# A change to a kernel

A Trainium2 kernel in raw Bass. Each change is traced through the code before it is run; then its result is given, and at the end why.

## The inputs

From the reference program:

~~~python
D_MODEL = 1024
BATCH = 1
SEQ = 512
DEPTH = 1
SB_HEADS = 8
SB_HEAD_DIM = 64
SB_WIDTH = SB_HEADS * SB_HEAD_DIM
SB_BLOCK = 128
GDN_HEADS = 4
GDN_HEAD_DIM = 128
GDN_WIDTH = GDN_HEADS * GDN_HEAD_DIM
GDN_CONV = 4
GDN_CHUNK = 64
D_MIX = SB_WIDTH + GDN_WIDTH
D_IN = 3 * SB_WIDTH + 4 * GDN_WIDTH + 2 * GDN_HEADS
PEER_HEADS = 8
PEER_NKEYS = 128
PEER_EXPERTS = PEER_NKEYS * PEER_NKEYS
PEER_DKEY = 256
PEER_HALF = PEER_DKEY // 2
PEER_TOPK = 16
PEER_TOKEN_BLOCK = 128
EPS = 1e-6
kernel_name = 'hybrid_stickbreak_gdn_peer'
_drawn_inputs = setup_inputs
def setup_inputs(seed: int = 0) -> dict:
    key = jax.random.key(seed)
    ks = jax.random.split(key, 17)
    f32 = jnp.float32
    L = DEPTH
    def nrm(k, shape, scale):
        return jax.random.normal(k, shape, f32) * scale
    def gain(k, shape):
        return 1.0 + 0.02 * jax.random.normal(k, shape, f32)
    dt = jnp.exp(jax.random.uniform(ks[8], (L, GDN_HEADS), f32, math.log(1e-3), math.log(1e-1)))
    return {
        'x': jax.random.normal(ks[0], (BATCH, SEQ, D_MODEL), f32),
        'norm1_g': gain(ks[1], (L, D_MODEL)),
        'w_in': nrm(ks[2], (L, D_MODEL, D_IN), D_MODEL ** -0.5),
        'sb_q_norm_g': gain(ks[3], (L, SB_HEAD_DIM)),
        'sb_k_norm_g': gain(ks[4], (L, SB_HEAD_DIM)),
        'sb_out_norm_g': gain(ks[5], (L, SB_HEAD_DIM)),
        'gdn_conv_w': nrm(ks[6], (L, GDN_CONV, 3 * GDN_WIDTH), GDN_CONV ** -0.5),
        'gdn_a_log': jnp.log(jax.random.uniform(ks[7], (L, GDN_HEADS), f32, 1.0, 16.0)),
        'gdn_dt_bias': dt + jnp.log(-jnp.expm1(-dt)),
        'gdn_out_norm_g': gain(ks[9], (L, GDN_HEAD_DIM)),
        'w_out': nrm(ks[10], (L, D_MIX, D_MODEL), D_MIX ** -0.5),
        'norm2_g': gain(ks[11], (L, D_MODEL)),
        'peer_w_q': nrm(ks[12], (L, D_MODEL, PEER_HEADS * PEER_DKEY), D_MODEL ** -0.5),
        'peer_keys1': nrm(ks[13], (L, PEER_HEADS, PEER_NKEYS, PEER_HALF), PEER_HALF ** -0.5),
        'peer_keys2': nrm(ks[14], (L, PEER_HEADS, PEER_NKEYS, PEER_HALF), PEER_HALF ** -0.5),
        'peer_u': nrm(ks[15], (L, PEER_EXPERTS, D_MODEL), D_MODEL ** -0.5),
        'peer_v': nrm(ks[16], (L, PEER_EXPERTS, D_MODEL), PEER_TOPK ** -0.5),
    }
def setup_inputs(seed=0):
    import zlib
    import numpy as np
    out = dict(_drawn_inputs(seed))
    spreads = {}
    factors = {'sb_q_norm_g': 5.552,
     'sb_k_norm_g': 6.448,
     'sb_out_norm_g': 3.399,
     'gdn_out_norm_g': 15.256,
     'norm2_g': 13.034}
    for name, (base, spread) in spreads.items():
        noise = np.random.default_rng([zlib.crc32(name.encode()), seed]).standard_normal(out[name].shape)
        drawn = base * np.exp(spread * noise) if base else spread * noise
        out[name] = __import__('jax').numpy.asarray(drawn.astype(out[name].dtype))
    for name, factor in factors.items():
        out[name] = (out[name] * factor).astype(out[name].dtype)
    return out
~~~

## The kernel

This version passes the check below. Parts that the changes do not touch are left out, as marked.

~~~python
import math
from contextlib import ExitStack
import concourse.bass as bass
from concourse import mybir
ALU = mybir.AluOpType
ACT = mybir.ActivationFunctionType
AX = mybir.AxisListType
F32 = mybir.dt.float32
I32 = mybir.dt.int32
U32 = mybir.dt.uint32
P = 128
D = 1024
T = 512
NT = T // P
DC = D // P
SBH, SBD = 8, 64
SBW = SBH * SBD
GH, GD = 4, 128
GW = GH * GD
CONV = 4
EPS = 1e-6
COL_GQ, COL_Z = 3 * SBW, 3 * SBW + 3 * GW
COL_AB = COL_Z + GW
PH, NKEYS, HALF, TOPK = 8, 128, 128, 16
NS = 2 * PH
SEL = PH * TOPK
# ... lines 27 to 30 left out
GT = 2
NG = NT // GT
TG = GT * P
BLOCK_COL = {"gq": COL_GQ, "gk": COL_GQ + GW, "gv": COL_GQ + 2 * GW, "z": COL_Z,
             "sq": 0, "sk": SBW, "sv": 2 * SBW}
CHANNELS = ("gq", "gk", "gv")
BLOCKS = [["gk", "gq", "gv", "z", "sk", "sq", "sv"], ["sk", "sq", "sv", "gk", "gq", "gv", "z"]]
WCOLS = 256
NBLK = 2 * len(BLOCKS[0])
NUNIT = 2 * NBLK
WRING = [3, 2]
AT_ONCE = [4, 2, 1, 1]
# ... lines 43 to 45 left out
UH = 2
UK = UH * TOPK
NQ = P // UK
UNITS = NT * PH // UH
# ... lines 50 to 56 stand in the diff
        out.append(m)
        want = len(extra) * (i + 1) // len(main)
        out += extra[j:want]
        j = want
    return out
# ... lines 62 to 68 left out
def recur(t):
    return [("nw", t, 0), ("vn", t, 0), ("os", t, 0), ("on", t, 0)]
def stick(tiles):
    steps = [(t, i) for t in tiles for i in range(SBH // AT_ONCE[t])]
    out = []
    for k in range(len(steps) + 2):
        if k < len(steps):
            out.append(("z",) + steps[k])
        if 1 <= k <= len(steps):
            out.append(("r",) + steps[k - 1])
        if k >= 2:
            out.append(("o",) + steps[k - 2])
    return out
def route(t):
    return [("h2T", t, 0), ("h2T", t, 1), ("q", t, 0), ("q", t, 1), ("s", t, 0), ("q", t, 2), ("s", t, 1),
            ("q", t, 3), ("s", t, 2), ("s", t, 3)]
def first_group():
    after = {0: [("ga", 0, 0)], 1: [("silu", 0, 0), ("ga", 0, 1)], 4: [("silu", 0, 3), ("ss", 0, 0)],
             5: [("silu", 0, 4), ("ga", 0, 2)], 8: [("silu", 0, 7), ("ss", 0, 1)],
             10: [("silu", 0, 9), ("qk", 0, 0), ("qk", 1, 0)], 13: [("mv", 0, 0)], 14: [("mv", 1, 0), ("mk", 0, 0)],
             15: [("mk", 1, 0)], 18: [("sn", 0, 1)], 19: [("sn", 1, 1)], 20: [("sback", 0, 1)],
             21: [("sback", 1, 1)], 22: [("sn", 0, 0)], 23: [("sn", 1, 0)], 24: [("sback", 0, 0)], 25: [("sback", 1, 0)]}
    head, late = [], []
    for u in range(NUNIT):
        at = head if u <= 5 else late
        at.append(("proj", 0, u))
        at += after[u] if u in after else [("silu", 0, u - 1)] if 1 <= u <= 12 else []
    chains = []
# ... lines 97 to 106 stand in the diff
             6: ("sn", 2, 0), 7: ("sn", 3, 0), 8: ("sback", 2, 0), 9: ("sback", 3, 0)}
    for u in range(12):
        out.append(("proj", 1, u))
        if u in norms:
            out.append(norms[u])
    out += stick([2, 3]) + [("osn", 2, 0), ("osn", 3, 0), ("ga", 1, 0)]
    for u in range(12, NUNIT):
        out.append(("proj", 1, u))
# ... lines 115 to 141 stand in the diff
    return at
def banks_of(step, turn):
    kind, t, i = step
    a, b = [(4, 5), (6, 7), (0, 1), (0, 1)][t]
    if kind in ("bc", "os") or kind == "y" and 1 <= i < NL - 1:
        return [a, b]
    if kind in ("kk", "x", "mk", "nw"):
        return [a]
    if kind in ("qk", "y", "mv", "vn"):
        return [b]
    if kind == "z":
        return [i % 2 + (0 if t < GT else 2)]
    if kind == "o":
        return [i % 2 + (2 if t < GT else 0)]
    if kind in ("h2T", "q", "s") or kind in ("mix", "wo") and t < GT:
        return [turn % 4]
    if kind in ("mix", "wo") or kind == "sback" and t >= GT:
        return [2 + turn % 2]
# ... lines 160 to 170 stand in the diff
    BEFORE, AT = first_group(), places()
    ORDER = BEFORE + [step for n in sorted(AT) for step in AT[n]]
    USE, filled_so_far, turn = {}, [0] * 8, 0
    for step in ORDER:
        got = banks_of(step, turn)
        for slot, b in enumerate(got):
# ... lines 177 to 183 left out
    with ExitStack() as ctx:
# ... lines 185 to 189 left out
        def at(kb, *shape):
            n = math.prod(shape)
            o = int(kb * KB)
            v = arena[:, o:o + n]
            if len(shape) == 2:
                v = v.rearrange("p (a b) -> p a b", a=shape[0])
            elif len(shape) == 3:
                v = v.rearrange("p (a b c) -> p a b c", a=shape[0], b=shape[1])
            return v
# ... lines 199 to 205 left out
        wab = at(187.5, DC, 2 * GH)
# ... lines 207 to 211 left out
        wbuf = [[at(24 + 8 * i, DC, WCOLS) for i in range(3)], [at(146 + 8 * i, DC, WCOLS) for i in range(2)]]
# ... lines 213 to 218 left out
        ztok = [at(170, GT, GW), at(174, GT, GW)]
        stage = {"sk": [at(142.25, GT, SBW), at(174, GT, SBW)], "sq": [at(146.25, GT, SBW), at(178, GT, SBW)]}
# ... lines 221 to 229 stand in the diff
            return [at(k, GH, P) for k in (i0, i1, i2, i2)]
        decT, kbT, AT_, TI, XW = (of_tiles(48 + 2 * i, 58 + 2 * i, 138 + 2 * i) for i in range(5))
        TT, qdT, attnT, kd, kbe, vb, nwT = (of_tiles(96 + 2 * i, 80 + 2 * i, 148 + 2 * i) for i in range(7))
        nv = of_tiles(110, 94, 182)
        og_sq = [at(k, GW) for k in (8, 12, 184, 184)]
# ... lines 235 to 241 stand in the diff
        UB, VB = 8, 8
        v_row = [at(16 + 4 * i, D) for i in range(VB)]
        u_row = [at(48 + 4 * i, D) for i in range(UB)]
        zrows = [at(80, UK * ZG), at(84.5, UK * ZG)]
        eid = [at(89 + 0.5 * i, SEL).bitcast(U32) for i in range(2)]
        gates = [at(90 + 0.5 * i, SEL) for i in range(2)]
# ... lines 248 to 257 left out
        g2b = at(106, D)
        qs = [at(110, NS, P), at(122, NS, P)]
        h2T = at(118, DC, P)
        iota = sb("iota", [P, TOPK])
        ident = sb("ident", [P, P])
# ... lines 263 to 272 left out
        st = sb("st", [P, 4, 32])
# ... lines 274 to 277 left out
        psum = ctx.enter_context(nc.psum_tensor("psum", [P, 8, 512], F32))
        bank = [psum[:, i] for i in range(8)]
# ... lines 280 to 282 left out
        w_block_in = [[sem(f"w{g}{i}_in") for i in range(WRING[g])] for g in range(NG)]
        x_in = [sem(f"x{t}_in") for t in range(NT)]
        res_in = [sem(f"res{t}_in") for t in range(NT)]
        bank_full = [sem(f"bank{b}_full") for b in range(8)]
        bank_read = [sem(f"bank{b}_read") for b in range(8)]
# ... lines 288 to 294 left out
        def filled(kind, t, i=0, slot=0):
            b, n = USE[kind, t, i, slot]
            return bank_full[b], n
        def read(kind, t, i=0, slot=0):
            b, n = USE[kind, t, i, slot]
            return bank_read[b], n
        def bank_for(kind, t, i=0, slot=0):
# ... lines 302 to 309 left out
        block = ctx.enter_context(nc.Block())
# ... lines 311 to 321 stand in the diff
                w_block(0, b)
            for b in range(WRING[0], NBLK):
                w_block(0, b)
                if b == WRING[0]:
                    sp.wait_ge(*filled("ht", 0, DC - 1))
# ... lines 327 to 350 stand in the diff
            for b in range(NBLK):
                w_block(1, b)
# ... lines 353 to 369 stand in the diff
                for q in range(NQ):
                    sp.dma_start(out_d[q * UK:(q + 1) * UK, i], xs[q::NQ, i]).then_inc(s["stored"], 16)
            sp.wait_ge(s["stored"], 16 * NQ * NT)
        @block.gpsimd
        def _(pool):
# ... lines 375 to 379 left out
            tri(ident[:], ones[:], ALU.is_equal, 0, 1, -1, 0.0).then_inc(s["ident_rdy"], 1)
# ... lines 381 to 411 left out
            def gather_u(i, c):
                n = i * SEL + c
                if c % TOPK == 0:
                    pool.wait_ge(s["eid_rdy"], i * PH + c // TOPK + 1)
# ... lines 416 to 429 left out
            pool.wait_ge(*filled("wo", 1, 1))
            for n in range(NT * SEL + UK):
                k, j = divmod(n, UK)
                if n < NT * SEL:
                    gather_u(*divmod(n, SEL))
                if n == UK // 2:
                    pool.wait_ge(s["h2p_rdy"], 1)
                    pool.wait_ge(*filled("h2T", 0, 1))
                    pool.memset(zrows[0], 0.0)
                    pool.memset(zrows[1], 0.0).then_inc(s["z_clear"], 1)
                if k == 1 and j == 0:
                    pool.wait_ge(*filled("q", 1, 3))
# ... lines 442 to 444 left out
        def _(pe):
# ... lines 446 to 450 left out
            def project(g, u):
                name, part, k = unit(g, u)
                slot, b = u // 2 % WRING[g], u // 2
                ps = claim("proj", g, u)
                if k == 0:
                    pe.wait_ge(w_block_in[g][slot], 16 * (b // WRING[g] + 1))
# ... lines 457 to 464 left out
                mm.then_inc(filled("proj", g, u)[0], 1)
            def gate_steps(g, i):
                if i == 0:
                    ps = claim("ga", g, 0)
                    pe.wait_ge(s["wab_in"], 16)
# ... lines 470 to 608 left out
            def step_(kind, t, i):
# ... lines 610 to 619 left out
                elif kind == "ss":
# ... lines 621 to 626 left out
                    mm.then_inc(filled("ss", t, i)[0], 1)
                elif kind == "sback":
# ... lines 629 to 633 left out
                    mm.then_inc(filled("sback", t, i)[0], 1)
                elif kind in ("z", "r", "o"):
                    attention(kind, t, i)
                elif kind == "mix":
# ... lines 638 to 640 left out
                    else:
                        pe.wait_ge(s["on_rdy"], t + 1)
# ... lines 643 to 645 left out
                    mm.then_inc(filled("mix", t, i)[0], 1)
                elif kind == "wo":
                    ps = claim("wo", t, i)
                    for a in range(2):
                        pe.wait_ge(*read("mix", t, a))
                    if i == 0:
                        pe.wait_ge(s["wout_in"], 16 * DC * (t // GT + 1))
                    for c in range(DC):
                        mm = pe.matmul(ps, mixT[t][:, c], w_out_s[t // GT][c][:, i * 512:(i + 1) * 512], start=c == 0, stop=c == DC - 1)
                    mm.then_inc(filled("wo", t, i)[0], 1)
                elif kind == "h2T":
                    ps = claim("h2T", t, i)
                    pe.wait_ge(s["h2_rdy"], t + 1)
                    for c in range(4):
                        mm = pe.transpose(ps[:, c * P:(c + 1) * P], h2[t][:, (4 * i + c) * P:(4 * i + c + 1) * P], ident[:])
                    mm.then_inc(filled("h2T", t, i)[0], 1)
                elif kind == "q":
                    ps = claim("q", t, i)
                    if i == 0:
                        pe.wait_ge(s["wq_in"], 16 * DC * (t // GT + 1))
                        for a in range(2):
                            pe.wait_ge(*read("h2T", t, a))
# ... lines 668 to 672 left out
                elif kind == "s":
                    ps = claim("s", t, i)
                    pe.wait_ge(*read("q", t, i))
                    pe.wait_ge(s["keys_in"], 16 * (t // GT + 1))
# ... lines 677 to 683 stand in the diff
                if j == 0:
                    if k % (SEL // UK) == 0:
# ... lines 686 to 690 left out
                        for half in range(2):
                            pe.wait_ge(*read("wo", i, half))
# ... lines 693 to 711 left out
            for n in range(NT * SEL + UK):
                for step in AT.get(n, []):
                    step_(*step)
                k, j = divmod(n, UK)
                if k >= 1 and j % NQ == NQ - 1:
                    rows(k - 1, j - NQ + 1)
# ... lines 718 to 724 stand in the diff
                    (ggc[:], gdn_out_norm_g[0].rearrange("(p o) -> p o", o=1))]
            for i, g in enumerate((sb_q_norm_g, sb_k_norm_g, sb_out_norm_g)):
                for half in range(2):
                    pars.append((sgc[half * SBD:(half + 1) * SBD, i:i + 1], g[0].rearrange("(p o) -> p o", o=1)))
            for dst, src in pars:
                act.dma_start(dst, src).then_inc(s["par_in"], 16)
            act.wait_ge(s["g1_in"], 16)
            def gate_steps(g, i):
# ... lines 733 to 738 stand in the diff
                    act.activation(gt2[:, tiles], gt2[:, tiles], ACT.Exp)
                    act.activation(gt3[:, tiles], ab[:, tiles, GH:], ACT.Exp, scale=-1.0)
                    act.drain()
# ... lines 742 to 747 stand in the diff
                    act.activation(ekd[:, tiles], sums[:, 1], ACT.Exp)
# ... lines 749 to 751 left out
            def projected(g, u):
                name, part, k = unit(g, u)
                ps = bank_for("proj", g, u)[:, 0:TG]
                act.wait_ge(*filled("proj", g, u))
                if name in CHANNELS:
# ... lines 757 to 759 left out
                    ins = act.copy(raw[g][n % 2][:, CONV - 1:], ps)
                elif name == "z":
                    ins = act.activation(ztok[g][:, k, part * WCOLS:(part + 1) * WCOLS], ps, ACT.Silu)
                else:
                    dst = sv[g] if name == "sv" else stage[name][g]
                    ins = act.copy(dst[:, k, part * WCOLS:(part + 1) * WCOLS], ps)
                ins.then_inc(read("proj", g, u)[0], 1)
            def silu(g, u):
                name, part, k = unit(g, u)
                n = UNITS_DONE.index(("proj", g, u))
                act.wait_ge(s["conv_done"], n + 1)
                dst = {"gk": gkT, "gq": gqT, "gv": gvT}[name][g][:, 2 * part + k]
                act.activation(dst, conv[g][n % 2], ACT.Silu).then_inc(s["silu_done"], 1)
            def attention(kind, t, i):
                n, g = STICKS.index((t, i)), t // GT
# ... lines 775 to 780 stand in the diff
                    act.activation(e, bank_for("z", t, i)[:, 0:width], ACT.Abs)
# ... lines 782 to 785 left out
                elif kind == "r":
# ... lines 787 to 789 left out
                    act.activation(wts[g][n % 2][:, 0:width], bank_for("z", t, i)[:, 0:width], ACT.Exp).then_inc(read("z", t, i)[0], 1)
# ... lines 791 to 795 left out
            def step_(kind, t, i):
# ... lines 797 to 809 left out
                elif kind == "ss":
                    act.drain()
                    if i:
                        act.wait_ge(*filled("ss", t, 0))
# ... lines 814 to 820 left out
                elif kind == "sback":
                    act.wait_ge(*filled("sback", t, i))
# ... lines 823 to 826 left out
                elif kind == "bc":
# ... lines 828 to 832 left out
                    for h in range(GH):
                        ins = act.activation(decT[t][:, h], decT[t][:, h], ACT.Exp, bias=ngc[:, t, h:h + 1])
                    ins.then_inc(s["dec_rdy"], 1)
                elif kind == "mk":
# ... lines 837 to 839 left out
                    for h in range(GH):
                        act.activation(kd[t][:, h], ps[:, h], ACT.Copy, scale=ekd[:, t, h:h + 1])
                        ins = act.activation(kbe[t][:, h], ps[:, h], ACT.Copy, scale=nbe[:, t, h:h + 1])
                    ins.then_inc(read("mk", t)[0], 1)
                elif kind == "mv":
                    act.wait_ge(s["gate_dve"], 3 * g + 2)
                    act.wait_ge(*filled("mv", t))
                    for h in range(GH):
                        ins = act.activation(vb[t][:, h], heads(bank_for("mv", t))[:, h], ACT.Copy, scale=beta[:, t, h:h + 1])
# ... lines 849 to 852 left out
                elif kind == "os":
# ... lines 854 to 857 left out
                    act.copy(og[g][:, t % GT], bank_for("os", t)).then_inc(read("os", t)[0], 1)
                elif kind == "osn":
# ... lines 860 to 862 left out
                    act.activation(osb_sq[t], osb[g][:, t % GT], ACT.Square).then_inc(s["osq_rdy"], 1)
                elif kind == "mix":
                    act.wait_ge(*filled("mix", t, i))
                    if t == 3 and i == 0:
                        act.wait_ge(*filled("wo", 2, 1))
                    gain = ggc[:] if i else sgc[:, 2:3]
                    act.activation(mixT[t][:, 4 * i:4 * i + 4], heads(bank_for("mix", t, i)), ACT.Copy, scale=gain
                                   ).then_inc(read("mix", t, i)[0], 1)
                elif kind == "h2T":
                    act.wait_ge(*filled("h2T", t, i))
                    if t and i == 0:
                        act.wait_ge(*filled("q", t - 1, 3))
                    act.copy(h2T[:, 4 * i:4 * i + 4], heads(bank_for("h2T", t, i))).then_inc(read("h2T", t, i)[0], 1)
                elif kind == "q":
                    act.wait_ge(*filled("q", t, i))
                    if t >= 2:
                        act.wait_ge(s["picked"], (t - 1) * PH)
                    act.copy(qs[t % 2][:, 4 * i:4 * i + 4], heads(bank_for("q", t, i))).then_inc(read("q", t, i)[0], 1)
                elif kind == "s":
                    act.wait_ge(*filled("s", t, i))
                    act.copy(qs[t % 2][:, 4 * i:4 * i + 4], heads(bank_for("s", t, i))).then_inc(read("s", t, i)[0], 1)
# ... lines 884 to 889 left out
            def finish(i):
                act.wait_ge(s["v_free"], SEL * (i + 1))
                for half in range(2):
                    ins = act.copy(xs[:, i, half * 512:(half + 1) * 512], bank[6 + half])
                ins.then_inc(s["y_out"], 1)
            def load_h2(i):
                act.wait_ge(s["h2_rdy"], i + 1)
                if i:
                    act.wait_ge(s["u_free"], i * SEL)
                else:
                    for b in (4, 5):
                        act.wait_ge(bank_read[b], BEFORE_USES[b])
                for half in range(2):
                    ins = act.copy(bank[4 + half], h2[i][:, half * 512:(half + 1) * 512])
                ins.then_inc(s["h2p_rdy"], 1)
            def gelu(k):
                c = slice(k % (SEL // UK) * UK, (k % (SEL // UK) + 1) * UK)
                act.wait_ge(s["dots_rdy"], k + 1)
                act.activation(gel[:, c], dots[:, c], ACT.Gelu).then_inc(s["gel_rdy"], 1)
            for step in BEFORE:
                step_(*step)
            for n in range(NT * SEL + 1):
                i, c = divmod(n, SEL)
                if i and c == 0 and i < NT:
# ... lines 914 to 919 stand in the diff
                    soft(SOFT[n])
                for step in AT.get(n, []):
                    step_(*step)
            finish(NT - 1)
        @block.vector
        def _(dve):
# ... lines 926 to 941 left out
            def scale_x(g):
# ... lines 943 to 950 left out
                dve.tensor_scalar(xn[g][:, 1], xn[g][:, 1], sc[:, 1:2], None, ALU.mult).then_inc(s["xn_rdy"], 1)
            def conv_unit(g, u):
                name, part, k = unit(g, u)
# ... lines 954 to 959 left out
                dve.wait_ge(*read("proj", g, u))
# ... lines 961 to 967 left out
                for j in range(1, CONV):
                    dve.drain()
                    ins = dve.scalar_tensor_tensor(c, r[:, j:j + TG], w[:, j:j + 1], c, ALU.mult, ALU.add)
# ... lines 971 to 1008 left out
                dve.tensor_copy(st[:, 3, 0:n], bank_for("ss", g, i)[:, 0:n]).then_inc(read("ss", g, i)[0], 1)
# ... lines 1010 to 1018 left out
            def norm_heads(v, sq, extra):
                ss, rs = st[:, 3, 0:SBH], st[:, 0, 0:SBH]
# ... lines 1021 to 1037 left out
            def delta(kind, t, i):
# ... lines 1039 to 1046 left out
                    dve.tensor_tensor(decT[t], heads(bank_for("bc", t)), causal_add[:].unsqueeze(1).to_broadcast([P, GH, P]), ALU.add
                                      ).then_inc(read("bc", t)[0], 1)
                    dve.wait_ge(s["silu_done"], 12 * g + 4)
                    dve.wait_ge(*filled("bc", t, 0, 1))
                    dve.tensor_tensor(kbT[t], gkT[g][:, :, tile_], heads(bank_for("bc", t, 0, 1)), ALU.mult
                                      ).then_inc(read("bc", t, 0, 1)[0], 1)
# ... lines 1053 to 1055 left out
                    dve.tensor_tensor(AT_[t], heads(bank_for("kk", t)), decT[t], ALU.mult).then_inc(read("kk", t)[0], 1)
                elif kind == "qk":
# ... lines 1058 to 1060 left out
                    dve.tensor_tensor(attnT[t], heads(bank_for("qk", t)), decT[t], ALU.mult).then_inc(read("qk", t)[0], 1)
# ... lines 1062 to 1077 left out
                elif kind == "os":
                    dve.wait_ge(*filled("os", t, 0, 1))
# ... lines 1080 to 1082 left out
                    dve.tensor_tensor(S, S, heads(bank_for("os", t, 0, 1)), ALU.add).then_inc(read("os", t, 0, 1)[0], 1)
                    dve.drain()
                    dve.engine_nop().then_inc(s["s_rdy"], 1)
                elif kind == "on":
                    ss, rs = st[:, 3, 0:GH], st[:, 0, 0:GH]
                    dve.wait_ge(*read("os", t))
                    dve.wait_ge(s["rs_rdy"], 2 * g + 2)
                    for u in range(unit_of(g, "z", 0, 0), unit_of(g, "z", 1, 1) + 1):
                        dve.wait_ge(*read("proj", g, u))
# ... lines 1092 to 1099 left out
                    for h in range(GH):
                        c = slice(h * GD, (h + 1) * GD)
                        ins = dve.scalar_tensor_tensor(og[g][:, t % GT, c], og[g][:, t % GT, c], rs[:, h:h + 1], ztok[g][:, t % GT, c],
                                                       ALU.mult, ALU.mult)
                    ins.then_inc(s["on_rdy"], 1)
            def norm2(t):
                xt = xs[:, t]
                if t >= 2:
                    dve.wait_ge(s["h2p_rdy"], t)
                    dve.wait_ge(*filled("h2T", t - 1, 1))
                if t == 0:
                    dve.wait_ge(s["g2_in"], 16)
                dve.drain()
                dve.tensor_tensor_reduce(h2[t], xt, xt, 1.0, 0.0, ALU.mult, ALU.add, st[:, 3, 0:1])
                dve.drain()
                rsqrt(st[:, 0, 0:1], st[:, 3, 0:1], 1.0 / D, EPS)
                dve.scalar_tensor_tensor(h2[t], xt, st[:, 0, 0:1], g2b, ALU.mult, ALU.mult).then_inc(s["h2_rdy"], 1)
            def step_(kind, t, i):
                g = t // GT
                if kind == "ht" and i == 0:
                    scale_x(t)
                elif kind == "proj" and unit(t, i)[0] in CHANNELS:
# ... lines 1122 to 1131 left out
                elif kind == "osn":
                    dve.wait_ge(s["osq_rdy"], t + 1)
                    norm_heads(osb[g][:, t % GT], osb_sq[t], 1.0).then_inc(s["osn_rdy"], 1)
                elif kind == "wo":
                    dve.wait_ge(*filled("wo", t, i))
                    dve.wait_ge(res_in[t], 16)
                    xv = xs[:, t, i * 512:(i + 1) * 512]
# ... lines 1139 to 1144 stand in the diff
            def top16(out, idx, vals, left):
                for o, i_, v, l_ in zip(out, idx, vals, left):
# ... lines 1147 to 1153 left out
                    dve.max(o[:, 8:16], l_)
                dve.drain()
# ... lines 1156 to 1170 stand in the diff
                top16([best], [pos], [cand], [crest])
                dve.drain()
# ... lines 1173 to 1178 stand in the diff
                for e, q in ((eq1, pos1), (eq2, pos2)):
                    dve.tensor_tensor(e, q.unsqueeze(2).to_broadcast([P, TOPK, TOPK]), idb16, ALU.is_equal)
                dve.drain()
                for e, a in ((eq1, 0), (eq2, 1)):
                    dve.tensor_tensor(e, e, topi[:, a].unsqueeze(1).to_broadcast([P, TOPK, TOPK]), ALU.mult)
                dve.drain()
                dve.tensor_reduce(id1, eq1, AX.X, ALU.add)
                dve.tensor_reduce(id2, eq2, AX.X, ALU.add)
                dve.drain()
                dve.scalar_tensor_tensor(into_id[:, c], id1, float(NKEYS), id2, ALU.mult, ALU.add).then_inc(s["eid_rdy"], 1)
                if h % UH == UH - 1:
                    k = (t * PH + h) // UH
                    if k >= 2 * PH // UH:
# ... lines 1192 to 1197 stand in the diff
                dve.wait_ge(s["e_out"], k + 1)
                dve.tensor_reduce(esum[:, 0:UH], v, AX.X, ALU.add)
                dve.drain()
                dve.reciprocal(erec[:, 0:UH], esum[:, 0:UH])
# ... lines 1202 to 1213 left out
                dve.tensor_tensor(zrows[k % 2].rearrange("p (g x) -> p g x", x=ZG)[:, :, 0:NQ].rearrange("p (a b) x -> p a b x", a=NQ),
                                  wT.rearrange("p (a b) -> p a b", a=NQ).unsqueeze(3).to_broadcast([P, NQ, UK // NQ, NQ]),
                                  quarter.unsqueeze(1).unsqueeze(1).to_broadcast([P, NQ, UK // NQ, NQ]),
                                  ALU.mult).then_inc(s["z_rdy"], 1)
# ... lines 1218 to 1224 stand in the diff
                if i and c == 0:
                    dve.wait_ge(s["h2p_rdy"], i + 1)
                dve.wait_ge(u_in[n % UB], 16 * (n // UB + 1))
                dve.tensor_tensor_reduce(u_row[n % UB], u_row[n % UB], h2p, 1.0, 0.0, ALU.mult, ALU.add,
                                         dots[:, c:c + 1]).then_inc(s["u_free"], 1)
                if c % UK == UK - 1:
                    dve.drain()
# ... lines 1232 to 1239 stand in the diff
_OUTS = ((1, T, D), "float32")
def kernel(**inputs):
    import numpy as _np
    import concourse.bacc as _bacc
# ... lines 1244 to 1256 stand in the diff
        args.append(nc.dram_tensor(f"in_{name}", v.shape, _mybir.dt.from_np(v.dtype), kind="ExternalInput").ap())
    out = nc.dram_tensor("out_0", _OUTS[0], _mybir.dt.from_np(_np.dtype(_OUTS[1])), kind="ExternalOutput").ap()
    layer_kernel(nc, *args, out)
    r = _run(nc, [arrays], core_ids=[0])
    return r.results[0]["out_0"]
~~~

## The check

Each version is built for the chip and then run in the instruction-level simulator with its race detector on. The run must end, and the outputs must be finite and agree with the reference within bounds. A version can fail by a data race, a semaphore race, a deadlock, NaN or inf, wrong values, a read of memory that it has not written, or a refusal by the build. The simulator fills memory that was never written with NaN and refuses most reads of bytes that still belong to an earlier tile.

## Change 1, to the kernel above

~~~diff
--- before.py
+++ after.py
@@ -50,7 +50,9 @@
 ZG, ZW = 36, 32
 CHOOSE_AT, CHOOSE_EVERY = SEL - 15, 14
 CHOSEN = {max((i - 1) * SEL + CHOOSE_AT + CHOOSE_EVERY * h, h): (i, h) for i in range(NT) for h in range(PH)}
-SOFT = {n + 1: (i * PH + h) // UH for n, (i, h) in CHOSEN.items() if h % UH == UH - 1}
+PARTS = 3
+PART_AT = {n + part: (i, h, part) for n, (i, h) in CHOSEN.items() for part in range(PARTS)}
+SOFT = {n + 2: (i * PH + h) // UH for n, (i, h) in CHOSEN.items() if h % UH == UH - 1}
 def spread(main, extra):
     out, j = [], 0
     for i, m in enumerate(main):
@@ -97,10 +99,14 @@
     for a, b in zip(inverse(0), inverse(1)):
         chains += [a, b]
     out = [("ht", 0, i) for i in range(DC)] + head + spread(late, chains)
-    out += spread(stick([0, 1]), recur(0) + recur(1))
-    out += [("osn", 0, 0), ("mix", 0, 0), ("mix", 0, 1), ("osn", 1, 0), ("wo", 0, 0), ("wo", 0, 1), ("n2", 0, 0)]
-    out += [("mix", 1, 0), ("mix", 1, 1), ("wo", 1, 0)] + route(0)[:2] + [("wo", 1, 1), ("n2", 1, 0)]
-    return out + route(0)[2:] + route(1)
+    out += [("z", 0, 0), ("z", 0, 1), ("nw", 0, 0), ("r", 0, 0), ("vn", 0, 0), ("r", 0, 1), ("o", 0, 0), ("os", 0, 0),
+            ("o", 0, 1), ("on", 0, 0), ("osn", 0, 0), ("z", 1, 0), ("z", 1, 1), ("nw", 1, 0), ("mix", 0, 1),
+            ("r", 1, 0), ("vn", 1, 0), ("mix", 0, 0), ("r", 1, 1), ("o", 1, 0), ("wo", 0, 0), ("z", 1, 2), ("o", 1, 1),
+            ("wo", 0, 1), ("n2", 0, 0), ("z", 1, 3), ("r", 1, 2), ("os", 1, 0), ("r", 1, 3), ("o", 1, 2), ("o", 1, 3)]
+    out += route(0)[:2] + [("on", 1, 0), ("osn", 1, 0), ("q", 0, 0), ("mix", 1, 1), ("mix", 1, 0), ("s", 0, 0), ("wo", 1, 0),
+                           ("choose", 0, 0), ("wo", 1, 1), ("n2", 1, 0), ("q", 0, 1), ("s", 0, 1), ("q", 0, 2), ("s", 0, 2),
+                           ("q", 0, 3), ("s", 0, 3)]
+    return out + route(1)
 def second_group():
     out = [("ht", 1, i) for i in range(DC)]
     norms = {2: ("sn", 2, 1), 3: ("sn", 3, 1), 4: ("sback", 2, 1), 5: ("sback", 3, 1),
@@ -115,27 +121,27 @@
         if 13 <= u <= 24:
             out.append(("silu", 1, u - 1))
         out += {13: [("ga", 1, 1)], 16: [("ss", 1, 0)], 17: [("ga", 1, 2)], 20: [("ss", 1, 1)]}.get(u, [])
+    mixed = [[("mix", t, 0), ("mix", t, 1), ("wo", t, 0), ("wo", t, 1)] for t in (2, 3)]
     for t in (2, 3):
         steps = inverse(t)
-        out += steps[:2] + [("qk", t, 0)] + steps[2:8] + [("mv", t, 0)] + steps[8:12] + [("mk", t, 0)] + steps[12:]
+        out += steps[:2] + [("qk", t, 0), ("mv", t, 0), ("mk", t, 0)] + steps[2:10]
+        out += steps[10:] if t == 2 else spread(steps[10:], mixed[0])
         out += recur(t)
-    out += [("mix", 2, 0), ("mix", 2, 1), ("wo", 2, 0), ("wo", 2, 1)]
-    out += [("mix", 3, 0), ("mix", 3, 1), ("wo", 3, 0), ("wo", 3, 1)]
+    out += mixed[1]
     cost = {"ht": 0.4, "proj": 1.5, "silu": 0.0, "ga": 0.5, "ss": 0.7, "sn": 0.9, "sback": 0.6, "o": 0.5, "bc": 1.2,
             "kk": 0.8, "qk": 0.8, "mk": 0.6, "mv": 0.6, "nw": 0.8, "os": 1.2, "on": 1.2, "mix": 0.6, "wo": 2.2}
     return [(step, cost.get(step[0], 1.0)) for step in out]
-BEGIN, END = 27, 205
+BEGIN, END = 25, 207
 def places():
     at = {}
     steps = second_group()
-    free = [n for n in range(BEGIN, END) if n not in CHOSEN]
     total, done = sum(c for _, c in steps), 0.0
     for step, c in steps:
-        at.setdefault(free[int(done / total * len(free))], []).append(step)
+        at.setdefault(BEGIN + int(done / total * (END - BEGIN)), []).append(step)
         done += c
     at.setdefault(END + 1, []).append(("n2", 2, 0))
     for j, step in enumerate(route(2)):
-        at.setdefault(END + 7 + 2 * j, []).append(step)
+        at.setdefault(END + 9 + 3 * j, []).append(step)
     at.setdefault(2 * SEL + 64, []).append(("n2", 3, 0))
     for j, step in enumerate(route(3)):
         at.setdefault(2 * SEL + 86 + 2 * j, []).append(step)
@@ -160,11 +166,10 @@
     if kind in ("ht", "proj", "ss", "sback") or kind == "ga" and i != 1:
         return [turn % 4 if t == 0 or kind == "sback" else 2 + turn % 2]
     return []
-def layer_kernel(nc, x, norm1_g, w_in, sb_q_norm_g, sb_k_norm_g, sb_out_norm_g, gdn_conv_w, gdn_a_log,
+def layer_kernel(nc, x, norm1_g, w_in, w_ab, sb_q_norm_g, sb_k_norm_g, sb_out_norm_g, gdn_conv_w, gdn_a_log,
                  gdn_dt_bias, gdn_out_norm_g, w_out, norm2_g, peer_w_q, keys_t, peer_u, peer_v, out):
     x_d = x[0].rearrange("(t p) d -> p t d", p=P)
     out_d = out[0].rearrange("(t p) d -> p t d", p=P)
-    w_in_d = w_in[0].rearrange("(c p) n -> p c n", p=P)
     w_out_d = w_out[0].rearrange("(c p) n -> p c n", p=P)
     w_q_d = peer_w_q[0].rearrange("(c p) n -> p c n", p=P)
     u_d, v_d = peer_u[0], peer_v[0]
@@ -221,9 +226,9 @@
         squares = [at(150.25, SBW), at(182, SBW)]
         gsq = [at(152.25, GH, TG), at(178, GH, TG)]
         sqT = [at(174, SBH // 2, TG), at(170, SBH // 2, TG)]
-        ez = [[at(68, 512), at(70, 512)], [at(174, 512), at(176, 512)]]
-        sp_ = [[at(72, 512), at(74, 512)], [at(178, 512), at(180, 512)]]
-        wts = [[at(76, 512), at(78, 512)], [at(182, 512), at(184, 512)]]
+        ez = [[at(126, 512), at(128, 512)], [at(174, 512), at(176, 512)]]
+        sp_ = [[at(130, 512), at(132, 512)], [at(178, 512), at(180, 512)]]
+        wts = [[at(134, 512), at(136, 512)], [at(182, 512), at(184, 512)]]
         osb = [at(178, GT, SBW), at(130, GT, SBW)]
         og = [at(182, GT, GW), at(134, GT, GW)]
         def of_tiles(i0, i1, i2):
@@ -235,7 +240,7 @@
         osb_sq = [at(k, SBW) for k in (10, 14, 184, 184)]
         mixT = [at(k, DC, P) for k in (8, 12, 118, 118)]
         h2 = [at(k, D) for k in (80, 102, 102, 102)]
-        w_out_s = [[at(48 + 4 * c, D) for c in range(DC)], [at(170 + 4 * c, D) for c in range(DC)]]
+        w_out_s = [[at(48 + 4 * c, D) for c in range(DC)], [at(k, D) for k in (194.5, 198.5, 178, 110, 114, 162, 166, 170)]]
         w_q_s = [[at(16 + 8 * c if c < 4 else 138 + 8 * (c - 4), NS * HALF) for c in range(DC)],
                  [at(138 + 8 * c, NS * HALF) for c in range(DC)]]
         keysT = at(130, NS, NKEYS)
@@ -311,11 +316,11 @@
         @block.sync
         def _(sp):
             def w_block(g, b):
-                c0 = BLOCK_COL[BLOCKS[g][b // 2]] + (b % 2) * WCOLS
+                block_ = BLOCK_COL[BLOCKS[g][b // 2]] // WCOLS + b % 2
                 slot = b % WRING[g]
                 if b >= WRING[g]:
                     sp.wait_ge(*filled("proj", g, 2 * (b - WRING[g]) + 1))
-                sp.dma_start(wbuf[g][slot], w_in_d[:, :, c0:c0 + WCOLS]).then_inc(w_block_in[g][slot], 16)
+                sp.dma_start(wbuf[g][slot], w_in[block_]).then_inc(w_block_in[g][slot], 16)
             for t in range(GT):
                 sp.dma_start(xn[0][:, t], x_d[:, t]).then_inc(x_in[t], 16)
             for b in range(WRING[0]):
@@ -327,24 +332,23 @@
                     sp.wait_ge(*filled("ht", 0, DC - 2))
                     for t in range(GT):
                         sp.dma_start(xs[:, t], x_d[:, t]).then_inc(res_in[t], 16)
-            sp.dma_start(keysT, keys_t[0].rearrange("a d n -> d a n")).then_inc(s["keys_in"], 16)
-            sp.wait_ge(*filled("proj", 0, NUNIT - 1))
-            for c in range(4):
-                sp.dma_start(w_q_s[0][c], w_q_d[:, c]).then_inc(s["wq_in"], 16)
-            sp.wait_ge(*filled("sback", 1, 0))
-            for c in range(4, DC):
-                sp.dma_start(w_q_s[0][c], w_q_d[:, c]).then_inc(s["wq_in"], 16)
+            for c in range(5, DC):
+                sp.dma_start(w_out_s[0][c], w_out_d[:, c]).then_inc(s["wout_in"], 16)
             sp.wait_ge(*filled("y", 0, NL - 1))
             sp.wait_ge(*filled("y", 1, NL - 1))
             for t in range(GT):
                 sp.wait_ge(*read("qk", t))
+            for c in range(5):
+                sp.dma_start(w_out_s[0][c], w_out_d[:, c]).then_inc(s["wout_in"], 16)
+            sp.wait_ge(*filled("proj", 0, NUNIT - 1))
+            sp.wait_ge(*filled("sback", 1, 0))
             for c in range(DC):
-                if c == 5:
-                    for i in range(SBH // AT_ONCE[1]):
-                        sp.wait_ge(*filled("o", 1, i))
-                sp.dma_start(w_out_s[0][c], w_out_d[:, c]).then_inc(s["wout_in"], 16)
+                sp.dma_start(w_q_s[0][c], w_q_d[:, c]).then_inc(s["wq_in"], 16)
             sp.wait_ge(*filled("os", 0))
             sp.dma_start(g2b, norm2_g[0].partition_broadcast(P)).then_inc(s["g2_in"], 16)
+            for i in range(SBH // AT_ONCE[1]):
+                sp.wait_ge(*filled("o", 1, i))
+            sp.dma_start(keysT, keys_t[0].rearrange("a d n -> d a n")).then_inc(s["keys_in"], 16)
             sp.wait_ge(*filled("q", 1, 3))
             for t in range(GT, NT):
                 sp.dma_start(xn[1][:, t - GT], x_d[:, t]).then_inc(x_in[t], 16)
@@ -353,17 +357,27 @@
                 if b == 4:
                     for t in range(GT, NT):
                         sp.dma_start(xs[:, t], x_d[:, t]).then_inc(res_in[t], 16)
+            for i in (SBH // AT_ONCE[3] - 2, SBH // AT_ONCE[3] - 1):
+                sp.wait_ge(*filled("o", 3, i))
+            sp.wait_ge(*filled("ss", 1, 1))
+            for c in range(5):
+                if c == 3:
+                    sp.wait_ge(s["picked"], PH)
+                sp.dma_start(w_out_s[1][c], w_out_d[:, c]).then_inc(s["wout_in"], 16)
+            sp.wait_ge(*filled("mk", 3))
+            sp.wait_ge(*filled("mv", 3))
+            sp.wait_ge(*read("qk", 3))
+            for c in range(5, DC):
+                sp.dma_start(w_out_s[1][c], w_out_d[:, c]).then_inc(s["wout_in"], 16)
             sp.wait_ge(*filled("os", 3))
             sp.wait_ge(*read("os", 3, 0, 1))
-            for c in range(4):
+            sp.wait_ge(s["on_rdy"], NT)
+            for c in (0, 1, 2, 6):
                 sp.dma_start(w_q_s[1][c], w_q_d[:, c]).then_inc(s["wq_in"], 16)
-            sp.wait_ge(s["on_rdy"], NT)
-            for c in range(DC):
-                sp.dma_start(w_out_s[1][c], w_out_d[:, c]).then_inc(s["wout_in"], 16)
             sp.wait_ge(*filled("mix", 3, 1))
             sp.dma_start(keysT, keys_t[0].rearrange("a d n -> d a n")).then_inc(s["keys_in"], 16)
             sp.wait_ge(*filled("wo", 3, 1))
-            for c in range(4, DC):
+            for c in (3, 4, 5, 7):
                 sp.dma_start(w_q_s[1][c], w_q_d[:, c]).then_inc(s["wq_in"], 16)
             for i in range(NT):
                 sp.wait_ge(s["y_out"], i + 1)
@@ -677,7 +691,7 @@
                     for j in range(4 * i, 4 * i + 4):
                         mm = pe.matmul(ps[:, j % 4 * NKEYS:(j % 4 + 1) * NKEYS], qs[t % 2][:, j], keysT[:, j], start=True, stop=True)
                     mm.then_inc(filled("s", t, i)[0], 1)
-                else:
+                elif kind in ("bc", "kk", "qk", "x", "y", "mk", "mv", "nw", "vn", "os"):
                     delta(kind, t, i)
             def rows(k, j):
                 i = k * UK // SEL
@@ -718,7 +732,7 @@
         @block.scalar
         def _(act):
             act.dma_start(g1c[:], norm1_g).then_inc(s["g1_in"], 16)
-            act.dma_start(wab, w_in_d[:, :, COL_AB:COL_AB + 2 * GH]).then_inc(s["wab_in"], 16)
+            act.dma_start(wab, w_ab).then_inc(s["wab_in"], 16)
             pars = [(cwc[:], gdn_conv_w),
                     (abc[:, 0:GH], gdn_a_log[0].partition_broadcast(P)),
                     (abc[:, GH:2 * GH], gdn_dt_bias[0].partition_broadcast(P)),
@@ -733,6 +747,7 @@
                 tiles = of(g)
                 if i == 1:
                     act.wait_ge(s["par_in"], 16 * len(pars))
+                    act.preload_act_table_set("natural_log_exp_and_others")
                     if g == 0:
                         act.activation(ea, abc[:, 0:GH], ACT.Exp)
                     act.wait_ge(s["gate_dve"], 3 * g + 1)
@@ -742,6 +757,7 @@
                     act.activation(gt2[:, tiles], gt2[:, tiles], ACT.Ln, bias=1.0).then_inc(s["gate_act"], 1)
                 elif i == 2:
                     act.wait_ge(*filled("ga", g, 2))
+                    act.preload_act_table_set("natural_log_exp_and_others")
                     sums = bank_for("ga", g, 2)[:, 0:3 * GT * GH].rearrange("p (a t h) -> p a t h", a=3, t=GT)
                     act.mul(ngc[:, tiles], sums[:, 0], -1.0)
                     act.activation(egc[:, tiles], sums[:, 0], ACT.Exp)
@@ -775,6 +791,8 @@
                 width = (t + 1) * AT_ONCE[t] * P
                 if kind == "z":
                     e = ez[g][n % 2][:, 0:width]
+                    if n == 0:
+                        act.preload_act_table_set("natural_log_exp_and_others")
                     act.wait_ge(*filled("z", t, i))
                     if n >= 2:
                         act.wait_ge(s["sp_rdy"], n - 1)
@@ -914,6 +932,7 @@
                     load_h2(i)
                 if n and n % UK == 0:
                     gelu(n // UK - 1)
+                    act.preload_act_table_set("natural_log_exp_and_others")
                 if i and c == UK:
                     finish(i - 1)
                 if n in SOFT:
@@ -1139,6 +1158,9 @@
                     dve.tensor_tensor(xv, xv, bank_for("wo", t, i), ALU.add).then_inc(read("wo", t, i)[0], 1)
                 elif kind == "n2":
                     norm2(t)
+                elif kind == "choose":
+                    for part in range(PARTS):
+                        choose(0, 0, part)
                 elif kind in ("bc", "kk", "qk", "x", "y", "os", "on"):
                     delta(kind, t, i)
             idb16 = iota[:].unsqueeze(1).to_broadcast([P, TOPK, TOPK])
@@ -1156,15 +1178,17 @@
                 for o, i_, v, l_ in zip(out, idx, vals, left):
                     ins = dve.max_index(i_[:, 8:16], o[:, 8:16], l_)
                 return ins
-            def choose(t, h):
-                c = slice(h * TOPK, (h + 1) * TOPK)
-                into_id, into_gate = eid[t % 2], gates[t % 2]
+            def choose_pairs(t, h):
                 dve.wait_ge(*read("s", t, h // 2))
                 dve.drain()
                 sc_ = [qs[t % 2][:, 2 * h + a] for a in range(2)]
                 top16([top[:, 0], top[:, 1]], [topi[:, 0], topi[:, 1]], sc_, [rest[:, 0], rest[:, 1]])
                 dve.drain()
                 dve.engine_nop().then_inc(s["picked"], 1)
+            def choose_best(t, h):
+                c = slice(h * TOPK, (h + 1) * TOPK)
+                into_gate = gates[t % 2]
+                dve.drain()
                 dve.tensor_tensor(cand.rearrange("p (a b) -> p a b", a=TOPK), top[:, 0].unsqueeze(2).to_broadcast([P, TOPK, TOPK]),
                                   top[:, 1].unsqueeze(1).to_broadcast([P, TOPK, TOPK]), ALU.add)
                 dve.drain()
@@ -1173,6 +1197,10 @@
                 ins = dve.tensor_scalar(into_gate[:, c], best, best[:, 0:1], None, ALU.subtract)
                 if h % UH == UH - 1:
                     ins.then_inc(s["best_rdy"], 1)
+            def choose_rows(t, h):
+                c = slice(h * TOPK, (h + 1) * TOPK)
+                into_id = eid[t % 2]
+                dve.drain()
                 dve.tensor_scalar(pos1, pos, 4, None, ALU.logical_shift_right)
                 dve.tensor_scalar(pos2, pos, TOPK - 1, None, ALU.bitwise_and)
                 dve.drain()
@@ -1192,6 +1220,13 @@
                         dve.wait_ge(s["v_free"], (k - 2 * PH // UH + 1) * UK)
                     dve.drain()
                     dve.transpose(eidT[k % (2 * PH // UH)], into_id[:, (h - UH + 1) * TOPK:(h + 1) * TOPK]).then_inc(s["eidT_rdy"], 1)
+            def choose(t, h, part):
+                if part == 0:
+                    choose_pairs(t, h)
+                elif part == 1:
+                    choose_best(t, h)
+                else:
+                    choose_rows(t, h)
             def weigh(k):
                 c = slice(k * UK % SEL, k * UK % SEL + UK)
                 v = gates[k * UK // SEL % 2][:, c].rearrange("p (h k) -> p h k", h=UH)
@@ -1218,7 +1253,6 @@
             dve.memset(S, 0.0).then_inc(s["s_rdy"], 1)
             for step in BEFORE:
                 step_(*step)
-            choose(0, 0)
             dve.wait_ge(s["h2p_rdy"], 1)
             for n in range(NT * SEL):
                 i, c = divmod(n, SEL)
@@ -1232,8 +1266,8 @@
                     dve.engine_nop().then_inc(s["dots_rdy"], 1)
                 for step in AT.get(n, []):
                     step_(*step)
-                if n in CHOSEN and n:
-                    choose(*CHOSEN[n])
+                if n in PART_AT and PART_AT[n][:2] != (0, 0):
+                    choose(*PART_AT[n])
                 if c % UK == 1 and n >= UK:
                     weigh(n // UK - 1)
             weigh(UNITS - 1)
@@ -1244,13 +1278,16 @@
     from concourse import mybir as _mybir
     from concourse.bass_utils import run_bass_kernel_spmd as _run
     a = {k: _np.asarray(v) for k, v in inputs.items()}
+    w = a["w_in"][0].reshape(DC, P, -1).transpose(1, 0, 2)
+    a["w_in"] = w[:, :, :COL_AB].reshape(P, DC, COL_AB // WCOLS, WCOLS).transpose(2, 0, 1, 3)
+    a["w_ab"] = w[:, :, COL_AB:]
     a["norm1_g"] = a["norm1_g"][0].reshape(DC, P).T
     a["gdn_conv_w"] = a["gdn_conv_w"][0].reshape(CONV, 3 * GH, P).transpose(2, 1, 0)
     keys = _np.stack([a.pop("peer_keys1")[0], a.pop("peer_keys2")[0]], 1)
     a["keys_t"] = keys.reshape(1, NS, NKEYS, HALF).transpose(0, 1, 3, 2)
     nc = _bacc.Bacc("TRN2", target_bir_lowering=False, num_devices=1)
     arrays, args = {}, []
-    for name in ("x", "norm1_g", "w_in", "sb_q_norm_g", "sb_k_norm_g", "sb_out_norm_g", "gdn_conv_w", "gdn_a_log",
+    for name in ("x", "norm1_g", "w_in", "w_ab", "sb_q_norm_g", "sb_k_norm_g", "sb_out_norm_g", "gdn_conv_w", "gdn_a_log",
                  "gdn_dt_bias", "gdn_out_norm_g", "w_out", "norm2_g", "peer_w_q", "keys_t", "peer_u", "peer_v"):
         v = _np.ascontiguousarray(a[name])
         arrays[f"in_{name}"] = v
~~~

### Trace

1. Hunks in order.
 - Constants: `PARTS`, `PART_AT`, and `SOFT` moved to n+2.
 - `first_group`: hand-written order for z/r/o, recurrence, `mix`, `wo`, `n2`, and a new "choose" step. It changes bank turns and all engines' programs.
 - `second_group`/`places`: mv and mk are hoisted, mix(2) is interleaved into tile 3's inverse, the range becomes 25..207, and route(2) is spaced by 3.
 - Signature: `w_ab` is added and `w_in` is laid out per block.
 - Arena: `ez`, `sp_`, `wts` of group 0 move from 68..80 to 126..138. `w_out_s[1]` is scattered over 194.5, 198.5, 178, 110, 114, 162, 166, 170.
 - SP: block loads, then reordered `w_out_s[0]`, `w_q_s[0]`, `keysT`, `w_out_s[1]` and `w_q_s[1]` loads.
 - PE: `delta` only for named kinds. ACT: `w_ab` and table preloads. DVE: "choose", with `choose` split into three parts.
 - Host: reshapes of `w_in` and `w_ab`.

2. Host layout. `w` is [P, DC, D_IN]. COL_AB = 1536+1536+512 = 3584 = 14*256, so `w_in` becomes [14, P, 8, 256]. `block_ = BLOCK_COL[...] // WCOLS + b % 2`: for "z", 3072//256 = 12, then 12 or 13. All starts are multiples of 256. `wbuf` is [P, 8, 256], which matches. `wab` is [P, 8, 8], as is `w_ab`. This closes.

3. Split chooser. `PART_AT` keys are n, n+1, n+2. Within tile 0, CHOSEN has h at max(-128+113+14h, h): 0, 1, 13, 27, 41 and so on. For h=0 the keys are 0,1,2; for h=1 they are 1,2,3, and the later dict entries win: 1→(0,1,0), 2→(0,1,1), 3→(0,1,2). Does head 0 lose its parts? The "choose" step in BEFORE runs all three parts for (0,0), and the remaining n=0 entry is skipped by `PART_AT[n][:2] != (0, 0)`. The other heads are 12 or 14 apart, so no part is lost. `top`, `best` and `pos` are reused only after part 2. `SOFT` at n+2 matches part 2, where `eid` is finished, while `best_rdy` comes at n+1. Closed.

4. `keysT` (16*128*4 = 8 KiB, 130..138) against the new `ez`/`sp_`/`wts` of group 0 (126..138). `sp.wait_ge(*filled("o", 1, i))` for all of tile 1's o steps precedes the `keysT` load. Tile 0's are earlier on PE, whose matmuls complete in order per the Trainium skill's TensorE page. `qs[1]` (122..130) is written after q(1,·) fills, later still. Closed for these. Whether other hidden buffers lie at 126..138 or 68..80 earlier is in left-out lines.

5. `w_out_s[1]` at 110..118 is `qs[0]`. c=3 and 4 wait for `picked` >= 8, so tile 0's eight top16 reads are over. `qs[0]` is rewritten by ACT at q(2,·), which waits `filled("q", 2, i)`, and PE reaches that after wo(3,1). Closed. Slot 178..182 was `sp_[1]`, whose readers end before o(3,7). 170..174 was `sqT[1]`, read by z steps before o(3,7). Closed for these two buffers, `sp_[1]` and `sqT[1]`. The users of 194.5..202.5 are in left-out lines.

6. The new first-group order brings `("n2", 0, 0)` before `("os", 1, 0)`: "("wo", 0, 1), ("n2", 0, 0), ("z", 1, 3), ("r", 1, 2), ("os", 1, 0)". Where does n2 write? `dve.tensor_tensor_reduce(h2[t], xt, xt, ...)` with `h2[0] = at(80, D)`: 1024*4 bytes = 80..84. Question: what still lives in 80..84?
 `TT, qdT, attnT, ... = (of_tiles(96 + 2 * i, 80 + 2 * i, 148 + 2 * i) ...)`. For tile 1, TT[1] is at 80..82, qdT[1] at 82..84 and attnT[1] at 84..86, each GH*P*4 = 2 KiB.

7. Is qdT[1] still needed at that point? PE's `delta` body is left out, but the banks constrain it. "os" has two banks: slot 0 is copied by ACT into `og` as the recurrence output, and slot 1 is added into S. The tile's output is the decayed q against S plus attention against the new values. "nw" claims only bank a and "vn" only bank b, and vn must be complete before its values can be used. The q-times-state term therefore lands in os slot 0, and its operand is qdT. PE reads qdT[1] in os(1,0).

8. Is there a wait that orders the two? For t=0 norm2 prints only `dve.wait_ge(s["g2_in"], 16)`. The SP load behind it waits for `filled("os", 0)`, tile 0 and not tile 1. The preceding DVE steps wo(0,0) and wo(0,1) wait on `filled("wo", 0, i)`, issued by PE before os(1,0). DVE's own os(1,0), with `filled("os", 1, 0, 1)`, comes after n2. So DVE may write 80..84 before PE's read of 82..84. Nothing printed puts the read first. In the former order both os steps preceded n2 on DVE, whose os step waits for PE, so the address was safe then. If n2 always won, the loss would be finite wrong values; in either case the intended read is not protected from this overwrite. TT[1] is a lesser matter: it feeds nw/vn, and both come before wo(0,1) on PE.

9. A second place: mix(0,1) now precedes mix(0,0). ACT writes `mixT[0][:, 4:8]`, which is 8+2 = 10..12. `osb_sq[0]` is `at(10, SBW)`, also 10..12, and DVE reads it in osn(0,0) through `norm_heads(osb[g]..., osb_sq[t], 1.0)`. PE's mix with i=1 waits on `pe.wait_ge(s["on_rdy"], t + 1)`. In DVE order on(0,0) comes before osn(0,0), so `on_rdy`=1 says nothing about the osn reads. ACT's mix step waits only for `filled("mix", 0, 1)`. The old order put mix(0,0) first, so any wait for `osn_rdy` there covered this write. The intervening z(1,0), z(1,1) and nw(1,0) steps may impose later DVE progress through left-out lines, so tile 0 is possible rather than shown.

10. The same for tile 1: `("osn", 1, 0), ("q", 0, 0), ("mix", 1, 1), ("mix", 1, 0)`. `mixT[1][:, 4:8]` is 14..16 and `osb_sq[1]` is 14..16. Between osn and mix(1,1) only q(0,0) intervenes. It is a PE and ACT step whose printed waits are `wq_in` and `read("h2T", 0, a)`, both possible before DVE's osn(1). PE then needs `on_rdy` >= 2, given before osn(1) on DVE. ACT can therefore overwrite the squares while DVE sums them: a second unordered pair, subject to the bank claim that is left out.

11. Other places. The `wout_in` total before tile 0's wo is 8*16 = 128, and group 1's loads come after `filled("q", 1, 3)`, so PE's two thresholds hold. `wq_in` likewise totals 128 and then 256. The preloads name one set holding both exp and ln, which the Trainium skill's ScalarE page lists. For deadlock: SP's wait for `picked` >= 8 needs DVE only up to about n=83, and PE's wo(2) comes late in the 25..207 range; no cycle is seen.

12. Weighing. The firmest fault is n2(0,0) writing `h2[0]` over qdT[1] with no wait that puts PE's os(1,0) first. Next come ACT's mixT writes over `osb_sq`. With the race detector on, the latter is reported as two unordered accesses to the same SBUF bytes before any output comparison. Wrong values come second. The forecast is a data race.

Verdict before the run: it fails with a data race (chance of passing: 6 in 100).

### Result

The version deadlocked.

~~~text
DeadlockException: Deadlock detected!
simulate(): machine quiescent with 6 timeline(s) still parked — deadlock:
  Core 0: PE waits for ACT, ACT waits for PE.
  Core 0: PE is stuck at I-5159 (EventSemaphore, just before kernel.py:659): bank0_read (Sem137) is 12 and must be >= 13. ACT I-8922 (Activation, kernel.py:887) would add 1, but ACT is stuck at it; 55 more instructions would add to it.
  Core 0: ACT is stuck at I-8922 (Activation, kernel.py:887): bank0_full (Sem129) is 13 and must be >= 14. PE I-5163 (Matmult, kernel.py:659) would add 1, but comes 4 instructions after I-5159, where PE is stuck; 54 more instructions would add to it.
  Core 0: SP is stuck at I-109 (EventSemaphore, just before kernel.py:351): bank2_full (Sem131) is 12 and must be >= 13. PE I-5197 (Matmult, kernel.py:538) would add 1, but comes 30 instructions after I-5159, where PE is stuck; 47 more instructions would add to it.
  Core 0: PL is stuck at I-255 (EventSemaphore, just before kernel.py:432): bank3_full (Sem132) is 12 and must be >= 17. PE I-5221 (Matmult, kernel.py:538) would add 1, but comes 50 instructions after I-5159, where PE is stuck; 47 more instructions would add to it.
  Core 0: DVE is stuck at I-10183 (EventSemaphore, just before kernel.py:1158): bank2_full (Sem131) is 12 and must be >= 14. PE I-5197 (Matmult, kernel.py:538) would add 1, but comes 30 instructions after I-5159, where PE is stuck; 47 more instructions would add to it.
~~~

## Trying a fix

PE's stop at line 659 is `mix`(0,1): bank 0, with `bank0_read` 12, needs 13. The thirteenth fill is z(1,0), whose read ACT adds only in r(1,0). The change put mix(0,1) before r(1,0), so ACT at line 887 awaits fill 14, which PE cannot make. `turn % 4` gave bank 0; the other counts agree (wo(0,0) is bank 2's fourteenth, wo(1,1) bank 3's seventeenth). mix(0,0) would next meet z(1,1) in bank 1, before r(1,1). Banks 2 and 3 suit both mixes: their earlier o's are read by then, and the new order stays. Trace steps 6 to 10 name two overlaps not yet reached: n2(0,0) must follow os(1,0), and ACT's mix must follow `osn_rdy`.

~~~diff
--- before.py
+++ after.py
@@ -103,5 +103,5 @@
             ("o", 0, 1), ("on", 0, 0), ("osn", 0, 0), ("z", 1, 0), ("z", 1, 1), ("nw", 1, 0), ("mix", 0, 1),
             ("r", 1, 0), ("vn", 1, 0), ("mix", 0, 0), ("r", 1, 1), ("o", 1, 0), ("wo", 0, 0), ("z", 1, 2), ("o", 1, 1),
-            ("wo", 0, 1), ("n2", 0, 0), ("z", 1, 3), ("r", 1, 2), ("os", 1, 0), ("r", 1, 3), ("o", 1, 2), ("o", 1, 3)]
+            ("wo", 0, 1), ("z", 1, 3), ("r", 1, 2), ("os", 1, 0), ("n2", 0, 0), ("r", 1, 3), ("o", 1, 2), ("o", 1, 3)]
     out += route(0)[:2] + [("on", 1, 0), ("osn", 1, 0), ("q", 0, 0), ("mix", 1, 1), ("mix", 1, 0), ("s", 0, 0), ("wo", 1, 0),
                            ("choose", 0, 0), ("wo", 1, 1), ("n2", 1, 0), ("q", 0, 1), ("s", 0, 1), ("q", 0, 2), ("s", 0, 2),
@@ -160,5 +160,5 @@
     if kind == "o":
         return [i % 2 + (2 if t < GT else 0)]
-    if kind in ("h2T", "q", "s") or kind in ("mix", "wo") and t < GT:
+    if kind in ("h2T", "q", "s") or kind == "wo" and t < GT:
         return [turn % 4]
     if kind in ("mix", "wo") or kind == "sback" and t >= GT:
@@ -882,4 +882,5 @@
                 elif kind == "mix":
                     act.wait_ge(*filled("mix", t, i))
+                    act.wait_ge(s["osn_rdy"], t + 1)
                     if t == 3 and i == 0:
                         act.wait_ge(*filled("wo", 2, 1))
@@ -1129,4 +1130,5 @@
                 if t == 0:
                     dve.wait_ge(s["g2_in"], 16)
+                    dve.wait_ge(*filled("os", 1))
                 dve.drain()
                 dve.tensor_tensor_reduce(h2[t], xt, xt, 1.0, 0.0, ALU.mult, ALU.add, st[:, 3, 0:1])
~~~

The first group's mixes now claim banks 2 and 3, where each earlier fill has its reader earlier in the common order. The added waits name steps that precede them everywhere, so they close no cycle, and they order qdT[1] and `osb_sq` before their overwrites. The remaining risk is in buffers whose addresses or waits are left out, at 126 to 130 and from 194.5 up, and in the moved loads, which the deadlock could have hidden. A pass is more likely than not. Chance of passing: 70 in 100.

The patched version passed the check.

The run confirms that the cycle is gone; the version was not run on a chip. Moving `mix` to banks 2 and 3 cures the fault and gives up its rotation over four banks. The `n2`, `osn_rdy` and `os` edits guard overlaps that rest partly on left-out lines; no run tested them alone, so their need is not proven. The first moves n2(0,0) three steps later, still ahead of its place before the change; the try's "the new order stays" holds but for that step. That the banks of the earlier o's are read within the "o" steps rests on left-out lines; the pass agrees with it.

## Why change 1 failed

The rule comes from the code and the message: a claim waits for the previous use's read, and PE, ACT and DVE each follow `ORDER`. A bank of "z" is released only by the Exp of "r". Before the change, `spread(stick([0, 1]), ...)` finished every r before any mix, so a mix could share those banks. The waits are real semaphores on in-order streams, so a chip would hang too (not run).

The trace in hindsight. Step 11 went wrong: "no cycle is seen." For deadlock it checked only SP's `picked` wait and PE's wo(2). Step 1 had noted that the new order "changes bank turns", yet no step computed a bank. The printed `kind == "z"` rule, the `turn % 4` rule for mix and the read increment inside "r" were enough for suspicion. Before mix(0,1) the turn-takers are 8 ht, 28 proj, 2 ga, 2 ss and 4 sback: 44 in all, which gives bank 0 on the plain reading that each advances `turn` once.

Step 12's race ranking was not borne out: DVE stopped at wo(0,0), before n2(0,0), and ACT had not run a mix, so neither named overlap was reached. Both overlaps look likely from the printed addresses, and the patched version orders both. That PE reads qdT in "os", and that mix(·,0) already waited for `osn_rdy`, are inferred.

To carry over. When a step order interleaves users of rotating PSUM banks with steps whose bank is held across several steps, compute each claim's bank. Then check that the releasing read does not depend, through any engine's order or waits, on the new claim or on what follows it. Where one engine does both reads, the releasing read must come before the new claim's own read.
